# A change to a kernel

A Trainium2 kernel in raw Bass. Each change is traced through the code before it is run; then its result is given, and at the end why.

## The inputs

From the reference program:

~~~python
D_MODEL = 1024
BATCH = 1
SEQ = 512
DEPTH = 2
CHUNK = 64
N_EVEN = (DEPTH + 1) // 2
N_ODD = DEPTH // 2
EPS = 1e-6
POOL_WIDTH = D_MODEL // 2
POOL_WINDOWS = (2, 4, 8, 16)
POOL_N_GROUPS = len(POOL_WINDOWS)
POOL_GROUP = POOL_WIDTH // POOL_N_GROUPS
ATT_HEAD_DIM = 64
ATT_HEADS = (D_MODEL // 2) // ATT_HEAD_DIM
ATT_WIDTH = ATT_HEADS * ATT_HEAD_DIM
ATT_PREV_CHUNKS = 8
REL_CLIP = 256
MIX_IN = POOL_WIDTH + 3 * ATT_WIDTH
MIX_OUT = POOL_WIDTH + ATT_WIDTH
SSM_EXPAND = 2
SSM_D_INNER = SSM_EXPAND * D_MODEL
SSM_HEAD_DIM = 64
SSM_HEADS = SSM_D_INNER // SSM_HEAD_DIM
SSM_GROUPS = 8
SSM_HEADS_PER_GROUP = SSM_HEADS // SSM_GROUPS
SSM_D_STATE = 128
SSM_D_CONV = 4
SSM_CONV_DIM = SSM_D_INNER + 2 * SSM_GROUPS * SSM_D_STATE
SSM_IN = SSM_D_INNER + SSM_CONV_DIM + SSM_HEADS
DT_MIN = 0.001
DT_MAX = 0.1
MOE_GROUPS = 4
MOE_EXPERTS_PER_GROUP = 8
MOE_EXPERTS = MOE_GROUPS * MOE_EXPERTS_PER_GROUP
MOE_TOP_K = 2
MOE_D_FF = D_MODEL // 8
CTX_LEN = 256
GRID_W = 64
def setup_inputs(seed=0):
    out = dict(first_inputs(seed))
    for name, value in second_inputs(seed + 1).items():
        if name != "x":
            out[name + "_2"] = value
    return out
def setup_inputs(seed=0):
    import zlib
    import numpy as np
    out = dict(_drawn_inputs(seed))
    spreads = {}
    factors = {'rel_bias': 3.024,
     'ssm_conv_b': 3.513,
     'moe_b_group': 4.255,
     'moe_b_expert': 4.02,
     'cf_conv_b_2': 8.0,
     'cf_ln_b_2': 8.0,
     'att_sink_2': 8.0}
    for name, (base, spread) in spreads.items():
        noise = np.random.default_rng([zlib.crc32(name.encode()), seed]).standard_normal(out[name].shape)
        drawn = base * np.exp(spread * noise) if base else spread * noise
        out[name] = jnp.asarray(drawn.astype(out[name].dtype))
    for name, factor in factors.items():
        out[name] = (out[name] * factor).astype(out[name].dtype)
    return out
~~~

## The kernel

This version passes the check below. Parts that the changes do not touch are left out, as marked.

~~~python
from contextlib import ExitStack, contextmanager
import concourse.bass as bass
from concourse import mybir
F32 = mybir.dt.float32
ALU = mybir.AluOpType
ACT = mybir.ActivationFunctionType
AX = mybir.AxisListType.X
P = 128
S = 512
L = 256
D = 1024
KD = D // P
EPS = 1e-6
RING = 8
# ... lines 15 to 58 left out
class Count:
    def __init__(self, eng, key, sems, old, new):
        self.eng, self.key, self.sems, self.old, self.new = eng, key, sems, old, new
        self.n, self.local = {}, {}
        self.loop_name, self.i, self.last = None, None, None
    def landing(self, key, name):
        return self._bump(key, 16, name)
    def step(self, name=None):
        return self._bump(self.key, 1, name)
# ... lines 68 to 70 left out
        at = (key, self.loop_name, book[key])
# ... lines 72 to 77 left out
    def _value(self, at, lag=0):
# ... lines 79 to 85 left out
    def at(self, name, lag=0):
        return self._value(self.old[name], lag) if self.old else 1
    def own(self):
        return self._value(self.last)
    def doer(self, name):
        return self.sems(self.old[name][0] if self.old else self.key)
# ... lines 92 to 94 left out
        self.local, self.last = {}, None
# ... lines 96 to 102 left out
        self.last = (self.key, None, self.n.get(self.key, 0)) if self.n.get(self.key) else None
class Ring:
    def __init__(self, lane):
        self.lane, self.n, self.l, self.parts, self.cut = lane, 0, 0, [], None
    def next(self):
        if self.lane.loop_name is None:
            n = self.n
            self.n += 1
            if self.cut is None:
                return n % RING, ("use", n), self._flat(n - RING), 0
            slot = (n - self.cut) % RING2
            back = n - RING2 if n - RING2 >= self.cut else self.cut - 1 - (self.cut - 1 - slot) % RING
            return slot, ("use", n), self._flat(back), 0
        loop, l = self.lane.loop_name, self.l
        self.l += 1
        per = self.lane.old.get(("ring", loop), RING)
        back, lag = (l - RING, 0) if l >= RING else (l - RING + per, 1)
        return (self.n + l) % RING, ("use", loop, l), ("use", loop, back), lag
    def _flat(self, n):
        for start, per, count, loop in self.parts:
            if start <= n < start + per * count:
                return ("use", loop, (n - start) % per)
        return ("use", n) if n >= 0 else None
# ... lines 126 to 129 left out
    def leave(self, loop, count):
        self.lane.new[("ring", loop)] = self.l
# ... lines 132 to 134 left out
def program(nc, a, out, upto, old, new):
    ctx = ExitStack()
    with ctx:
# ... lines 138 to 147 left out
        ring = sb("ring", [P, RING, KD, P])
# ... lines 149 to 157 left out
        w_sum = ring[:, RING2:RING, :, :].rearrange("p a k n -> p (a k) n")
        AW = 29344
        arena = sb("arena", [P, AW])
# ... lines 161 to 173 left out
        tensor_done, scalar_done, vector_done, gpsimd_done = (
            sems("tensor_done"), sems("scalar_done"), sems("vector_done"), sems("gpsimd_done"))
# ... lines 176 to 188 left out
        weights_landed = [sems(f"weights_{i}") for i in range(RING)]
# ... lines 190 to 203 left out
        for _n, _w in (("zero", 1), ("one", 1), ("warm", 1), ("eps", 1), ("eps2", 1), ("mod", 96), ("mod2", 96), ("A", 8), ("A2", 8),
# ... lines 205 to 225 left out
        def bank(name):
            return psum[:, old.get(("bank", name), 0), :]
# ... lines 228 to 300 left out
        held.append([ring[:, i].rearrange("p k n -> p (k n)") for i in (RING2, RING2 + 1)]
# ... lines 302 to 304 left out
        spare_tiles = [ring[:, 0:3].rearrange("p a k n -> p (a k n)"), ring[:, 3:6].rearrange("p a k n -> p (a k n)"),
# ... lines 306 to 309 left out
        CTX_FIRST = [("att_k", 0), ("att_v", 0), ("att_q", 0)]
        CTX_LAST = [("att_q", 1), ("att_q", 2), ("att_q", 3), ("cf_g", 0), ("cf_a", 0)]
# ... lines 312 to 378 left out
        pT_context = w_sum.rearrange("p m n -> p (m n)")[:, 2 * S:4 * S].rearrange("p (a b) -> p a b", b=S)
# ... lines 380 to 421 left out
        COL = dict(ret_q=0, ret_k=512, ret_v=1024, ret_z=1536, sc_b=2048, sc_c=2560, sc_x=3072, sc_z=3584, cf_a=4096,
                   cf_g=4608, cf_z=5120, att_q=5632, att_k=6144, att_v=6272, att_z=6400, gates=6912)
        KEYS = (("att_k", 0), ("att_v", 0))
        def first_pairs(l):
            cf = lambda c: (("cf_g", l, c), ("cf_a", l, c))
            q = lambda c: (("att_q", l, c), ("att_q", l, c + 1))
            return [cf(0), q(0), cf(1), q(2), cf(2), cf(3)]
# ... lines 429 to 441 left out
        def pairs(l):
            return first_pairs(l) + late_pairs(l)
        def after(a):
            some = first_pairs(a[1]) if a[0] in ("cf_g", "att_q") else late_pairs(a[1])
# ... lines 446 to 452 left out
        def before_sums(a):
            order = [p[0] for l in range(2) for p in pairs(l) if (p[0][0] == "by") == (a[0] == "by")]
            i = order.index(a)
            return order[i - 1] if i else None
        def depth(a):
            return 2 if a[0] == "by" else 4
        def sum_tile(a):
            return by_sum if a[0] == "by" else w_sum
        def blocks(a):
            if a[0] == "att_q" or a[0] in ("cf_g", "cf_a") and not ctx_here(*a):
# ... lines 463 to 468 left out
        def cu_parts(l, c, h):
            row = cu[c][:, 15:15 + S].rearrange("p (b h n) -> p h b n", h=2, n=P)[:, h]
            return [(row, 0, 2)] + ([(cu[c][:, 15 + CO + P * h:15 + CO + P * h + P].unsqueeze(1), 2, 3)] if ctx_here("cf_g", l, c) else [])
        def half4(t, h):
            return t.rearrange("p k n -> p (k n)").rearrange("p (j h n) -> p h j n", h=2, n=P)[:, h]
        def pair_dst(a):
            n, l, c = a[0], a[1], a[2]
            return {"ret_q": (rq, ("rq", l, c)), "ret_k": (rk, ("rk", l, c)), "ret_v": (rv, ("rv", l, c)),
                    "sc_c": (sc_in[:, 0, :], ("sc_cc", l, c)), "sc_x": (sc_in[:, 1, :], ("sc_xx", l, c)),
                    "sc_b": (sc_in[:, 0, :], ("sc_bb", l, c)), "att_q": (q_[:, c % 4, :], ("q_raw", l, c))}.get(n, (None, None))
# ... lines 479 to 494 left out
        def jobname(*x):
            return ("job",) + x
# ... lines 497 to 522 left out
        def _(eng):
            pe = Count(eng, "tensor_done", sems, old, new)
# ... lines 525 to 527 left out
            def job(*name):
                name = jobname(*name)
                if pe.loop_name is None:
# ... lines 531 to 537 left out
                    if b in held:
                        eng.wait_ge(pe.doer(("free",) + held[b]), pe.at(("free",) + held[b]))
                else:
# ... lines 541 to 543 left out
                    if b in st["in"]:
                        eng.wait_ge(pe.doer(("free",) + st["in"][b]), pe.at(("free",) + st["in"][b]))
                    else:
                        last = old.get(("lastjobs", pe.loop_name), {})
                        if b in last:
                            eng.wait_ge(pe.doer(("free",) + last[b]), pe.at(("free",) + last[b], lag=1))
# ... lines 550 to 553 left out
            def take(name=None):
                slot, use, _, _ = slots.next()
                if name is not None:
                    new[("slot", name)] = slot
                    new[("use", name)] = use
                eng.wait_ge(weights_landed[slot], pe.at(("landed",) + use))
                return ring[:, slot], ("freed",) + use
# ... lines 561 to 574 left out
            def pair(a, b, src, ready=None, between=None):
                nb = blocks(a)
                wa, used_a = take(a)
                wb, used_b = take(b)
# ... lines 579 to 585 left out
                low = lambda h: lambda k: flat(T3_first[:, k, :], nb) if h and a[0] in ("cf_g", "att_q") else halved(src[:, k, :], h, nb)
                high = lambda h: lambda k: halved(src[:, kd_ + k, :], h, nb)
                total = lambda j: lambda k: flat(T_[:, j, k, :], nb)
                s = lambda j: sum_tile(a)[:, kd_ * j:kd_ * j + kd_, :]
                x, x_full = job(*b, "0")
                if ready == "m":
                    for c in range(4):
                        eng.wait_ge(vector_done, pe.at(("mrg", a[1], c)))
# ... lines 594 to 600 stand in the diff
                        eng.wait_ge(vector_done, pe.at(("mrg", a[1], c)))
                w, w_full = job(*a, "0")
                product(w, wa[:, kd_:2 * kd_, :], high(0), True, ("P2", a))
# ... lines 604 to 626 stand in the diff
                    eng.wait_ge(vector_done, pe.at(("T4", ready, a[1])))
                product(x, wb[:, kd_:2 * kd_, :], total(2), False, [x_full, used_a, used_b])
            quads = {}
            def quad_part(q, kp):
                if kp == 0:
                    quads[q] = job("quad", q)
# ... lines 633 to 650 left out
            def norm_sum(name, src_n=KD, c=False, x=True):
# ... lines 652 to 661 left out
                for k in range(src_n):
# ... lines 663 to 672 left out
                    last = [("sq_used", name, k)]
                    if k == src_n - 1:
                        last.append(bc[1] if c else bx[1])
                    mm.then_inc(tensor_done, pe.step(last))
# ... lines 677 to 846 left out
            two = {}
# ... lines 848 to 855 left out
            def pair_head(g, n):
                a_, b_ = pair_jobs(g, n)
                wa, wb = take(("wa", g, n)), take(("wb", g, n))
                x = job(*b_[1:])
                half_product(x[0], wa[0][:, 0:4, :], low(0), True, ("Q1", g, n))
                w = job(*a_[1:])
                half_product(w[0], wa[0][:, 4:8, :], high(0), True, ("Q2", g, n))
                two[g, n] = wa, wb, x
            def pair_middle(g, n, beside=None):
                sums, st_ = pair_sum_tile(g, n), "A" if g == "A" else "ssm"
                wa, wb, x = two[g, n]
                z = job("ssm_z", g, n)
                eng.wait_ge(gpsimd_done, pe.at(("S1", "ssm", g, n)))
# ... lines 869 to 871 left out
                eng.wait_ge(gpsimd_done, pe.at(("S2", "ssm", g, n)))
                eng.wait_ge(vector_done, pe.at(("T2", st_)))
                half_product(x[0], sums[:, 4:8, :], total(g, 1), False, ("Q6", g, n))
                eng.wait_ge(scalar_done, pe.at(("copy_3", "ssm", g, n)))
                eng.wait_ge(gpsimd_done, pe.at(("S4", "ssm", g, n)))
                half_product(z[0], sums[:, 8:12, :], high(1), False, ("Q3", g, n))
                eng.wait_ge(scalar_done, pe.at(("copy_2", "ssm", g, n)))
                eng.wait_ge(gpsimd_done, pe.at(("S3", "ssm", g, n)))
                eng.wait_ge(vector_done, pe.at(("T3", st_)))
                half_product(x[0], wb[0][:, 0:4, :], low(1), False, ("Q7", g, n))
                if beside:
                    beside()
            def pair_tail(g, n):
                wa, wb, x = two[g, n]
                eng.wait_ge(vector_done, pe.at(("C22", "ssm", g, n)))
                eng.wait_ge(vector_done, pe.at(("T4", "A" if g == "A" else "ssm")))
                half_product(x[0], wb[0][:, 4:8, :], total(g, 2), False, [x[1], wa[1], wb[1]])
# ... lines 889 to 921 left out
            def scoresA(h):
                po, c = 64 * (h % 2), h // 2
                eng.wait_ge(scalar_done, pe.at(("qkA", c)))
                eng.wait_ge(scalar_done, pe.at(("qkA", 4 + c)))
                for t in range(4):
                    b, full = job("scA", h, t)
                    n = P * (t + 1)
                    nc.tensor.matmul(b[:, 0:n], qk[po:po + 64, c, t * P:(t + 1) * P],
                                            qk[po:po + 64, 4 + c, 0:n], start=True, stop=True).then_inc(tensor_done, pe.step(full))
# ... lines 931 to 936 left out
            for h in range(8):
# ... lines 938 to 950 left out
                po = 64 * (h % 2)
                for t in range(4):
                    mm = nc.tensor.matmul(b[po:po + 64, t * P:S], vTok[:, t, 64 * h:64 * h + 64],
# ... lines 954 to 1074 left out
            if stage_on(6):
                eng.wait_ge(small_landed, pe.at("small"))
                for l in range(2 if upto > 6 else 1):
# ... lines 1078 to 1105 left out
                    for n, q in KEYS:
                        linear((n, l, q), h_, c=l == 1, ready=("b2", l) if n == "att_k" else None)
# ... lines 1108 to 1110 left out
                    for i, (one, two) in enumerate(first_pairs(l)):
# ... lines 1112 to 1204 left out
                    def ret_kv(h):
                        eng.wait_ge(scalar_done, pe.at(("rk_tok", l, h)))
                        eng.wait_ge(gpsimd_done, pe.at(("rv_w", l, h)))
# ... lines 1208 to 1216 left out
                    def ret_out(h):
                        eng.wait_ge(scalar_done, pe.at(("rv_tok", l, h)))
                        eng.wait_ge(vector_done, pe.at(("rsc", l, h)))
                        eng.wait_ge(gpsimd_done, pe.at(("rq_w", l, h)))
# ... lines 1221 to 1289 left out
        def _(eng):
            sp = Count(eng, "sync_none", sems, old, new)
            slots = Ring(sp)
            outstanding = {}
            def put(src, dst=None):
                slot, use, before, lag = slots.next()
# ... lines 1296 to 1298 left out
                eng.dma_start(to, src).then_inc(weights_landed[slot], sp.landing(f"weights_{slot}", ("landed",) + use))
# ... lines 1300 to 1316 left out
            def expert_put(l, *some):
                for e in some:
# ... lines 1319 to 1322 left out
                            eng.wait_ge(tensor_done, sp.at(("full",) + (jobname("ssm", 7, "z1", "x") if l else jobname("cT", KD - 1))))
                    elif e == 2:
                        eng.wait_ge(tensor_done, sp.at(("full",) + jobname("out" + "AM"[l], 0, "x")))
                    elif e == 4:
                        eng.wait_ge(tensor_done, sp.at(("full",) + jobname("quad", QUAD_MOE[l])))
                    elif e == 5:
                        eng.wait_ge(tensor_done, sp.at(("full",) + jobname("h_tok", l, 3, 1)))
# ... lines 1330 to 1334 left out
                    elif e % HELD == 4:
                        eng.dma_start(ring[:, RING2:RING2 + 2].rearrange("p s k n -> p (s k n)"), w[:, 0:2 * D]).then_inc(expert_landed[4], sp.landing("expert_4", None))
# ... lines 1337 to 1417 left out
        def _(eng):
            ac = Count(eng, "scalar_done", sems, old, new)
# ... lines 1420 to 1429 left out
            def evac(job_, out_, n=S, rows=None, name=None):
                j = jobname(*job_)
                eng.wait_ge(ac.doer(("full",) + j), ac.at(("full",) + j))
# ... lines 1433 to 1437 left out
                eng.wait_ge(tensor_done, ac.at(("full",) + j))
                act(out_, bank(j)[:, 0:n], ACT.Tanh, scale=0.5).then_inc(scalar_done, ac.step(name))
            def squares(name, src, wait, n=KD, ctxs=None, first=0):
                for k in range(first, first + n):
                    wait(k)
                    prev = sq_state["hist"]
                    if len(prev) >= 2:
                        eng.wait_ge(ac.doer(("sq_used",) + prev[-2]), ac.at(("sq_used",) + prev[-2]))
                    if n == 1 and prev:
                        eng.wait_ge(ac.doer(("sq_used",) + prev[-1]), ac.at(("sq_used",) + prev[-1]))
# ... lines 1448 to 1452 left out
            def squares_of(kind, l, first):
                squares(("b2", 1) if kind == "b2" else "fin2", lambda k: xT[:, k, :],
                        lambda k: eng.wait_ge(vector_done, ac.at(("x_new", l + 1, k))), n=2, first=first,
# ... lines 1456 to 1465 left out
                    eng.wait_ge(tensor_done, ac.at(("full",) + j))
# ... lines 1467 to 1497 left out
                    eng.wait_ge(tensor_done, ac.at(("full",) + jobname("turn", QUAD_ORDER[QUAD_ORDER.index(q) - 1])))
# ... lines 1499 to 1534 left out
                eng.wait_ge(tensor_done, ac.at(("full",) + j))
# ... lines 1536 to 1546 left out
            for h in range(8):
                for t in range(4):
                    j = jobname("ptA", h, t)
                    eng.wait_ge(tensor_done, ac.at(("full",) + j))
                    if h >= 1:
                        eng.wait_ge(tensor_done, ac.at(("full",) + jobname("oA", h - 1)))
# ... lines 1553 to 1556 left out
                po = 64 * (h % 2)
                evac(("oA", h), aT[po:po + 64, 4 + h // 2, :], rows=(po, po + 64), name=("oA_c", h))
# ... lines 1559 to 1581 left out
                        eng.wait_ge(tensor_done, ac.at(("full",) + j))
# ... lines 1583 to 1601 left out
            if stage_on(3):
# ... lines 1603 to 1611 left out
                act(dtT[0:32, 1, :], dtT[0:32, 1, :], ACT.Ln, bias=col("one", rows=32)).then_inc(scalar_done, ac.step("dt_ln"))
# ... lines 1613 to 1627 left out
                def z_gate(g, zz):
# ... lines 1629 to 1631 left out
                    eng.wait_ge(ac.doer(("full",) + j), ac.at(("full",) + j))
# ... lines 1633 to 1648 left out
                        eng.wait_ge(tensor_done, ac.at(("full",) + j))
# ... lines 1650 to 1686 left out
                eng.wait_ge(tensor_done, ac.at(("full",) + j))
# ... lines 1688 to 1699 left out
                eng.wait_ge(tensor_done, ac.at(("full",) + j))
                act(rstd[:, 0:S], bank(j), ACT.Ln, bias=col("eps2"), scale=1.0 / D).then_inc(scalar_done, ac.step(("free",) + j))
                j = jobname("ss", "fin1", "x")
                eng.wait_ge(tensor_done, ac.at(("full",) + j))
# ... lines 1704 to 1707 left out
            if stage_on(6):
# ... lines 1709 to 1714 left out
                act(col("lgt", 0, 16), col("lgt", 0, 16), ACT.Ln, bias=col("one")).then_inc(scalar_done, ac.step("lgt"))
                zn = {"n": 0}
                def z_tanh_halves(z, order):
# ... lines 1718 to 1721 left out
                    for tag in order:
                        j = jobname(*z, tag)
                        eng.wait_ge(ac.doer(("full",) + j), ac.at(("full",) + j))
                        act(halved(zt(n), int(tag), nb), flat(bank(j), nb), ACT.Tanh, scale=0.5).then_inc(scalar_done, ac.step(("zt", n, tag)))
                def copies(a, b, beside=None):
                    w = blocks(a) * P
                    last = before(a)
                    x, z = bank(jobname(*b, "0")), bank(jobname(*a, "1"))
                    eng.wait_ge(tensor_done, ac.at(("P1", a)))
                    if last:
                        eng.wait_ge(vector_done, ac.at(("C22", last)))
# ... lines 1733 to 1735 left out
                    eng.wait_ge(tensor_done, ac.at(("P6", a)))
                    if last:
                        eng.wait_ge(vector_done, ac.at(("C12", last)))
                    copy(part_sum[:, 1, 0:w], x[:, 0:w]).then_inc(scalar_done, ac.step(("copy_2", a)))
                    eng.wait_ge(tensor_done, ac.at(("P5", a)))
# ... lines 1741 to 1746 left out
                    eng.wait_ge(tensor_done, ac.at(("full",) + j))
                    copy(halved(dst, 0, nb), flat(bank(j), nb)).then_inc(scalar_done, ac.step([("free",) + j, name + ("0",)]))
                for l in range(2 if upto > 6 else 1):
# ... lines 1750 to 1755 left out
                    for (n, q), to, name in zip(KEYS, (k_raw, v_raw), ("k_raw", "v_raw")):
# ... lines 1757 to 1762 left out
                    def cf_tanh(c):
                        eng.wait_ge(vector_done, ac.at(("cu_free", l, c)))
                        for h in range(2):
                            j = jobname("cf_g", l, c, "01"[h])
                            eng.wait_ge(ac.doer(("full",) + j), ac.at(("full",) + j))
# ... lines 1768 to 1777 left out
                    if cx:
                        eng.wait_ge(vector_done, ac.at(("cu_free", 0, 0)))
                        j = jobname("cf_g", 0, 0, "c")
                        eng.wait_ge(tensor_done, ac.at(("full",) + j))
                        act(cu[0][:, 15 + CO:15 + CO + L], bank(j)[:, 0:L], ACT.Tanh, scale=0.5).then_inc(scalar_done, ac.step([("free",) + j, ("cf_t", 0, 0, "c")]))
                    for i, (one, two) in enumerate(first_pairs(l)):
                        copies(one, two, beside=v_tok_out if i == 0 else None)
                        if one[0] == "cf_g":
                            cf_tanh(one[2])
                        else:
                            evac_half(two)
# ... lines 1789 to 1803 left out
                            eng.wait_ge(tensor_done, ac.at(("full",) + j))
# ... lines 1805 to 1811 left out
                        eng.wait_ge(tensor_done, ac.at(("full",) + jn))
# ... lines 1813 to 1822 left out
                            eng.wait_ge(tensor_done, ac.at(("full",) + jobname("av", l, rounds[r - 2][0])))
# ... lines 1824 to 1827 left out
                            eng.wait_ge(tensor_done, ac.at(("full",) + jn))
# ... lines 1829 to 1845 left out
                    def ret_decay(h):
# ... lines 1847 to 1850 left out
                        else:
                            eng.wait_ge(gpsimd_done, ac.at(("rq_w", l, h - 1)))
# ... lines 1853 to 1895 left out
                    for k in range(4):
                        eng.wait_ge(vector_done, ac.at(("cf_nd", l, k)))
                        if k == 0:
                            for pn, pk in sq_state["hist"]:
                                eng.wait_ge(ac.doer(("sq_used", pn, pk)), ac.at(("sq_used", pn, pk)))
# ... lines 1901 to 1919 left out
                    def gate_tanh(m, c, i, order):
# ... lines 1921 to 1925 left out
                        for tag in order:
                            j = jobname("gate", l, c, i, tag)
                            eng.wait_ge(ac.doer(("full",) + j), ac.at(("full",) + j))
# ... lines 1929 to 1949 left out
        def _(eng):
            ve = Count(eng, "vector_done", sems, old, new)
# ... lines 1952 to 1962 left out
            def full(*name):
                j = jobname(*name)
                eng.wait_ge(ve.doer(("full",) + j), ve.at(("full",) + j))
                return bank(j), ("free",) + j
            def landed(name):
                slot = old.get(("slot", name), 0)
                eng.wait_ge(weights_landed[slot], ve.at(("landed",) + old.get(("use", name), ("use", 0))))
                return ring[:, slot]
            def w_sums(a, b):
                wa, wb = landed(a), landed(b)
                last = before_sums(a)
                kd_, to = depth(a), sum_tile(a)
# ... lines 1975 to 1980 stand in the diff
                tt(wb[:, 0:kd_, :], wa[:, 0:kd_, :], wb[:, 0:kd_, :], ALU.subtract).then_inc(vector_done, ve.step(("S3", a)))
            def w_sum_4(a, b):
                slot = old.get(("slot", a), 0)
                last = before_sums(a)
                kd_, to = depth(a), sum_tile(a)
                if last:
                    eng.wait_ge(tensor_done, ve.at(("P3", last)))
                eng.wait_ge(vector_done, ve.at(("S2", a)))
                tt(to[:, 2 * kd_:3 * kd_, :], ring[:, slot, kd_:2 * kd_, :], to[:, kd_:2 * kd_, :], ALU.subtract).then_inc(vector_done, ve.step(("S4", a)))
            def combine(a, b, mid=None, late=None):
                nb = blocks(a)
                w = nb * P
                nxt = after(a)
                dst, name = pair_dst(a)
                ja0, ja1, jb0, jb1 = jobname(*a, "0"), jobname(*a, "1"), jobname(*b, "0"), jobname(*b, "1")
                eng.wait_ge(tensor_done, ve.at(("P2", a)))
                eng.wait_ge(scalar_done, ve.at(("copy_1", a)))
                if a[0] == "ret_q" and a[2]:
                    eng.wait_ge(gpsimd_done, ve.at(("rq_w", a[1], a[2] - 1)))
                to = flat(bank(ja0), nb) if dst is None else halved(dst, 0, nb)
                tt(to, flat(bank(ja0), nb), flat(part_sum[:, 0, :], nb), ALU.add).then_inc(vector_done, ve.step(
# ... lines 2002 to 2008 stand in the diff
                dst_b, name_b = pair_dst(b)
                to = flat(bank(jb1), nb) if dst_b is None else halved(dst_b, 1, nb)
                tt(to, flat(bank(jb0), nb), flat(part_sum[:, 0, :], nb), ALU.add).then_inc(vector_done, ve.step(
                    [("C22", a), ("full",) + jb1 if dst_b is None else name_b + ("1",)]))
                if late:
                    late()
                eng.wait_ge(tensor_done, ve.at(("P3", a)))
# ... lines 2016 to 2022 stand in the diff
                back = lambda x: x.rearrange("p (j r) -> p r j", r=4)
                if q < 6:
                    tt(back(col("mod", 16 * q, 16)), b[:, 0:16].rearrange("p (r j) -> p r j", j=4),
                       back(V("ada_b", 16 * q, 16)), ALU.add).then_inc(vector_done, ve.step([free, ("quad", q)]))
                    return
                bv = b[:, 0:32].rearrange("p (r v j) -> p r v j", v=2, j=4)
# ... lines 2029 to 2059 left out
            v.memset(col("one"), 1.0).then_inc(vector_done, ve.step())
# ... lines 2061 to 2071 left out
            eng.wait_ge(tensor_done, ve.at(("full",) + jobname("xT", KD - 1)))
# ... lines 2073 to 2078 left out
            def half_sums(to, st_):
                tt(to[:, 0], half(0, 1), half(0, 0), ALU.subtract).then_inc(vector_done, ve.step(("T1", st_)))
                eng.wait_ge(vector_done, ve.own())
                tt(to[:, 1], half(4, 1), to[:, 0], ALU.subtract).then_inc(vector_done, ve.step(("T2", st_)))
                eng.wait_ge(vector_done, ve.own())
                tt(to[:, 2], half(4, 0), to[:, 1], ALU.subtract).then_inc(vector_done, ve.step(("T4", st_)))
            def half_sum_3(st_):
                tt(half(0, 1), half(4, 1), half(0, 1), ALU.subtract).then_inc(vector_done, ve.step(("T3", st_)))
# ... lines 2087 to 2105 left out
            eng.wait_ge(tensor_done, ve.at(("full",) + jobname("inA", 1, "x")))
# ... lines 2107 to 2109 left out
            def pooling(g):
# ... lines 2111 to 2126 left out
                tt(other[:, 0:16], other[:, 16:32], src[:, 16:32], ALU.subtract).then_inc(vector_done, ve.step())
                stt(other[:, 32:16 + S], cur[:, 32:16 + S], 1.0 / WIN[g], src[:, 32:16 + S], ALU.mult, ALU.subtract).then_inc(vector_done, ve.step())
# ... lines 2129 to 2149 left out
                        eng.wait_ge(tensor_done, ve.at(("full",) + jobname("ptA", h - 2, t)))
# ... lines 2151 to 2188 left out
            def route(l):
# ... lines 2190 to 2200 left out
                tt(r1[:, :, 0:4], G, bc(m, 4), ALU.subtract).then_inc(vector_done, ve.step())
# ... lines 2202 to 2235 left out
                tt(rs_[:, 4, :], rs_[:, 3, :], rs_[:, 2, :], ALU.subtract).then_inc(vector_done, ve.step(("top2", l)))
# ... lines 2237 to 2258 left out
                tt(e_col[0:32, 3:4], e_col[0:32, 2:3], e_col[0:32, 1:2], ALU.subtract).then_inc(vector_done, ve.step())
# ... lines 2260 to 2277 left out
                tt(in_one[:, :, :], passed[:, :, 0:STEPS], passed[:, :, 1:STEPS + 1], ALU.subtract).then_inc(vector_done, ve.step())
# ... lines 2279 to 2357 left out
            if stage_on(3):
# ... lines 2359 to 2377 left out
                            eng.wait_ge(tensor_done, ve.at(("full",) + jobname("cb", g - 1, 3)))
# ... lines 2379 to 2412 left out
                def arg(h, t):
# ... lines 2414 to 2417 left out
                    ts(g_seg[:, h % 4, SOFF[t]:SOFF[t] + S - t * P], acs_b[:, h % 2, t * P:S],
                       dtTok[:, t, 32 + h:33 + h], 0.0, ALU.subtract, ALU.min).then_inc(vector_done, ve.step(("arg", h)))
# ... lines 2420 to 2468 left out
                        eng.wait_ge(tensor_done, ve.at(("full",) + jobname("ssm", 0, "z1", "x")))
# ... lines 2470 to 2558 left out
            if stage_on(6):
# ... lines 2560 to 2562 left out
                stt(col("lg", 0, 16), col("small", 0, 16), 0.0, col("lgt", 0, 16), ALU.min, ALU.subtract).then_inc(vector_done, ve.step())
# ... lines 2564 to 2581 left out
                for l in range(2 if upto > 6 else 1):
# ... lines 2583 to 2585 left out
                    if l:
                        modulated(("b2", l), V("norm_w_2", 8 * l, 8), M2(1, 0, 8), lambda k: M2(0, k), lambda k: xT[:, k, :],
                                  ctx_part=(M2(1, 0, 8, 1), lambda k: M2(0, k, 1, 1)))
                    lo0, lo1 = half4(hT[:, 0:4, :], 0), half4(hT[:, 0:4, :], 1)
                    hi0, hi1 = half4(hT[:, 4:8, :], 0), half4(hT[:, 4:8, :], 1)
                    rows_of = lambda j: T_sum[:, j].rearrange("p k (b n) -> p (k b) n", n=P)
                    eng.wait_ge(vector_done, ve.own())
# ... lines 2593 to 2602 stand in the diff
                            v.memset(cu[c][:, o:o + 15], 0.0).then_inc(vector_done, ve.step([("cu_free", l, c)]))
                    if cx:
                        x_between()
                    cw = lambda k, c: V(f"cf_conv_w_2{'ab'[l]}", 4 * k + c)
                    def glu(c):
                        for h in (1, 0):
                            eng.wait_ge(scalar_done, ve.at(("cf_t", l, c, "01"[h])))
# ... lines 2610 to 2629 left out
                    eng.wait_ge(ve.doer(("sq_used", ("b2", l), KD - 1)), ve.at(("sq_used", ("b2", l), KD - 1)))
# ... lines 2631 to 2642 left out
                    first = first_pairs(l)
# ... lines 2644 to 2648 left out
                    combine(*first[0], late=rotate_k)
                    glu(0)
                    taps(3)
                    combine(*first[1], mid=lambda: taps(3))
                    taps(4 if cx else 7)
                    combine(*first[2], mid=lambda: taps(6 if cx else 3), late=lambda: (rotate_q(0), rotate_q(1)))
                    glu(1)
                    taps(3 if cx else 1)
                    combine(*first[3], mid=lambda: taps(3))
                    taps(4 if cx else 7)
                    combine(*first[4], mid=lambda: taps(6 if cx else 3), late=lambda: (rotate_q(2), rotate_q(3)))
                    glu(2)
                    taps(3 if cx else 1)
                    combine(*first[5], mid=lambda: taps(6 if cx else 5), late=lambda: taps(3))
                    glu(3)
                    rounds = [(n, j) for n in x_tiles(l) for j in range(2)]
                    def att_max(r, n, j):
# ... lines 2666 to 2670 left out
                            eng.wait_ge(tensor_done, ve.at(("full",) + jobname("pt2", l, *rounds[r - 3], 4)))
# ... lines 2672 to 2689 left out
                        tt(col("stat", 16 * q + 12, 4), sink, col("stat", 16 * q, 4), ALU.subtract).then_inc(vector_done, ve.step(("nm2", l, n, j)))
# ... lines 2691 to 2706 left out
                    for r, (n, j) in enumerate(rounds):
# ... lines 2708 to 2719 left out
                        if r + 2 == len(rounds):
                            w_sums(*todo[0])
                            eng.wait_ge(tensor_done, ve.at(("full",) + jobname("pt2", l, n, j, 4)))
                            tt(rows_of(0), lo1, lo0, ALU.subtract).then_inc(vector_done, ve.step(("T1", "h", l)))
                            eng.wait_ge(vector_done, ve.own())
                            tt(rows_of(1), hi1, rows_of(0), ALU.subtract).then_inc(vector_done, ve.step(("T2", "h", l)))
                    zn["n"] += 4
                    eng.wait_ge(tensor_done, ve.at(("full",) + jobname("att_z", l, *z_parts(l, len(rounds) - 2)[0])))
                    tt(lo1, hi1, lo1, ALU.subtract).then_inc(vector_done, ve.step(("T3", "h", l)))
                    eng.wait_ge(vector_done, ve.own())
                    tt(rows_of(2), hi0, rows_of(1), ALU.subtract).then_inc(vector_done, ve.step(("T4", "h", l)))
                    eng.wait_ge(tensor_done, ve.at(("full",) + jobname("av", l, rounds[-1][0])))
                    w_sum_4(*todo[0])
# ... lines 2733 to 2801 left out
                    def ret_center(h):
                        for tag, o, w in parts(cx):
                            b, free = full("rm", l, h, tag)
                            stt(rnd[:, o:o + w], b[:, 0:w], 1.0 / P, ro[:, o:o + w], ALU.mult, ALU.subtract).then_inc(vector_done, ve.step([free, ("rnd", l, h, tag)]))
# ... lines 2806 to 2837 left out
                    def cf_center():
                        banks = [(o, w) + full("lm", l, tag) for tag, o, w in parts(cx, CO)]
                        for k in range(4):
                            for o, w, b, free in banks:
                                t_ = br[:, 8 + k, o:o + w]
                                stt(t_, b[:, 0:w], 1.0 / (4 * P), t_, ALU.mult, ALU.subtract).then_inc(vector_done, ve.step([("cf_nd", l, k)] + ([free] if k == 3 else [])))
# ... lines 2844 to 2877 left out
                    def merged_sums(k0, k1):
                        eng.wait_ge(vector_done, ve.own())
                        tt(part(1, k0, k1), side(4 + k0, 4 + k1, 1), part(0, k0, k1), ALU.subtract).then_inc(vector_done, ve.step(("T2", "m", l)))
                        tt(side(k0, k1, 1), side(4 + k0, 4 + k1, 1), side(k0, k1, 1), ALU.subtract).then_inc(vector_done, ve.step(("T3", "m", l)))
                        eng.wait_ge(vector_done, ve.own())
                        tt(part(2, k0, k1), side(4 + k0, 4 + k1, 0), part(1, k0, k1), ALU.subtract).then_inc(vector_done, ve.step(("T4", "m", l)))
                    def branch_sums(i):
# ... lines 2885 to 2889 left out
                        tt(to(0), at(0, 1), at(0, 0), ALU.subtract).then_inc(vector_done, ve.step())
                        eng.wait_ge(vector_done, ve.own())
                        tt(to(1), at(2, 1), to(0), ALU.subtract).then_inc(vector_done, ve.step(("T2", ("by", i), l)))
                        tt(at(0, 1), at(2, 1), at(0, 1), ALU.subtract).then_inc(vector_done, ve.step(("T3", ("by", i), l)))
                        eng.wait_ge(vector_done, ve.own())
                        tt(to(2), at(2, 0), to(1), ALU.subtract).then_inc(vector_done, ve.step(("T4", ("by", i), l)))
                    n = 0
                    w_sums(*todo[19])
                    w_sum_4(*todo[19])
                    for i in BY_ORDER:
                        branch_sums(i)
                        for c in (0, 2, 4, 6):
# ... lines 2902 to 2904 left out
                            if n == 30:
                                full("gate", l, 7, i, "0")
                                tt(part(0, 0, 4), side(0, 4, 1), side(0, 4, 0), ALU.subtract).then_inc(vector_done, ve.step(("T1", "m", l)))
# ... lines 2908 to 2956 left out
        def _(eng):
            po = Count(eng, "gpsimd_done", sems, old, new)
            g_ = nc.gpsimd
            def moe(l):
                token_limit, pair_limit, row_limit = eng.to_reg(S - 1), eng.to_reg(2 * S - 1), eng.to_reg(EXPERTS * P - 1)
                def fetch(i):
                    if i >= DEEP:
                        eng.wait_ge(tensor_done, po.at(("rows_used", l, i - DEEP)))
                    s, q = ORDER[i], i % DEEP
                    eng.indirect_dma_start(rows[:, q, :], None, h_dram[l],
                                           bass.IndirectOffsetOnAxis(ap=pair_u[:, 0, s:s + 1], axis=0), bounds_check=token_limit,
                                           oob_is_err=False).then_inc(rows_landed[q], po.landing(f"rows_{q}", ("rows", l, i)))
                def spare(j):
                    if j >= 2:
                        eng.wait_ge(tensor_done, po.at(("step_done", l, STATIC + j - 2)))
                    elif j:
                        eng.wait_ge(tensor_done, po.at(("full",) + jobname("h_tok", l, 3, 1)))
                        eng.wait_ge(vector_done, po.at(("w_slot", l)))
                        if l == 0:
                            g_.memset(spare_tiles[2], 0.0).then_inc(gpsimd_done, po.step())
                            g_.memset(spare_tiles[3], 0.0).then_inc(gpsimd_done, po.step("spare_clear"))
                            eng.wait_ge(gpsimd_done, po.at("spare_clear"))
                    else:
                        eng.wait_ge(tensor_done, po.at(("full",) + jobname("quad", QUAD_MOE[l])))
                    for h in range(2):
                        q = 2 * (j % 2) + h
                        eng.indirect_dma_start(spare_tiles[q], None, a[f"moe_w_{l}"].rearrange("e p n -> (e p) n"),
                                               bass.IndirectOffsetOnAxis(ap=spare_u[:, 2 * j + h:2 * j + h + 1], axis=0),
                                               bounds_check=row_limit,
                                               oob_is_err=False).then_inc(spare_landed[q], po.landing(f"spare_{q}", ("spare", l, j, h)))
                eng.wait_ge(h_rows_stored, 64 * (l + 1))
                eng.wait_ge(vector_done, po.at(("token_u", l)))
                for i in range(DEEP):
                    fetch(i)
                eng.wait_ge(vector_done, po.at(("spare_u", l)))
# ... lines 2992 to 2995 left out
                for i in range(STEPS):
# ... lines 2997 to 2999 left out
                    eng.wait_ge(vector_done, po.at(("y_rows", l, i)))
                    eng.indirect_dma_start(y_dram[l], bass.IndirectOffsetOnAxis(ap=pair_u[:, 1, s:s + 1], axis=0),
                                           y_rows[:, q, :], None, bounds_check=pair_limit,
                                           oob_is_err=False).then_inc(y_stored[q], po.landing(f"y_stored_{q}", ("y_out", l, i)))
                    if s >= STATIC and s + 2 < STEPS:
                        spare(s + 2 - STATIC)
            def pair_sums(g, n):
                to = pair_sum_tile(g, n)
                slot = [old.get(("slot", (w, g, n)), 0) for w in ("wa", "wb")]
                for w, s_ in zip(("wa", "wb"), slot):
                    eng.wait_ge(weights_landed[s_], po.at(("landed",) + old.get(("use", (w, g, n)), ("use", 0))))
                wa, wb = ring[:, slot[0]], ring[:, slot[1]]
                used = pair_before(g, n, 2)
                if used:
                    for q in ("Q5", "Q6", "Q3"):
                        eng.wait_ge(tensor_done, po.at((q,) + used))
                g_.tensor_tensor(to[:, 0:4, :], wb[:, 0:4, :], wb[:, 4:8, :], ALU.add).then_inc(gpsimd_done, po.step(("S1", "ssm", g, n)))
                eng.wait_ge(gpsimd_done, po.own())
                g_.tensor_tensor(to[:, 4:8, :], to[:, 0:4, :], wa[:, 0:4, :], ALU.subtract).then_inc(gpsimd_done, po.step(("S2", "ssm", g, n)))
                eng.wait_ge(gpsimd_done, po.own())
                g_.tensor_tensor(to[:, 8:12, :], wa[:, 4:8, :], to[:, 4:8, :], ALU.subtract).then_inc(gpsimd_done, po.step(("S4", "ssm", g, n)))
                g_.tensor_tensor(wb[:, 0:4, :], wa[:, 0:4, :], wb[:, 0:4, :], ALU.subtract).then_inc(gpsimd_done, po.step(("S3", "ssm", g, n)))
# ... lines 3022 to 3031 left out
            def query_decay(l, h):
                eng.wait_ge(vector_done, po.at(("rq", l, h)))
                eng.wait_ge(scalar_done, po.at(("q_decay", l, h)))
                if h:
                    eng.wait_ge(tensor_done, po.at(("ro_done", l, h - 1)))
                for d in range(2):
                    g_.tensor_tensor(rq_w[:, d, :, :], rq[:, 0:S].rearrange("p (t n) -> p t n", n=P),
                                     q_decay[:, d, :].unsqueeze(1).broadcast_to([P, 4, P]), ALU.mult).then_inc(gpsimd_done, po.step(("rq_w", l, h)))
            def value_decay(l, h):
                eng.wait_ge(scalar_done, po.at(("rv_tok", l, h)))
                eng.wait_ge(vector_done, po.at(("wc", l)))
                if h:
# ... lines 3044 to 3051 stand in the diff
def host_constants():
    import numpy as np
    p = np.arange(P)[:, None]
    t = {}
    t["ident"] = np.eye(P)
    t["causal"] = (np.arange(P)[None, :] >= p) * 1.0
# ... lines 3058 to 3137 left out
~~~

## The check

Each version is built for the chip and then run in the instruction-level simulator with its race detector on. The run must end, and the outputs must be finite and agree with the reference within bounds. A version can fail by a data race, a semaphore race, a deadlock, NaN or inf, wrong values, a read of memory that it has not written, or a refusal by the build. The simulator fills memory that was never written with NaN and refuses most reads of bytes that still belong to an earlier tile.

## Change 1, to the kernel above

~~~diff
--- before.py
+++ after.py
@@ -594,7 +594,7 @@
                 product(x, wa[:, 0:kd_, :], low(0), True, ("P1", a))
                 if ready == "m":
                     z, z_full = job(*a, "1")
-                    eng.wait_ge(vector_done, pe.at(("S1", a)))
+                    eng.wait_ge(pe.doer(("S1", a)), pe.at(("S1", a)))
                     eng.wait_ge(vector_done, pe.at(("T1", ready, a[1])))
                     product(z, s(0), total(0), True, ("P5", a))
                     for c in range(4, 8):
@@ -604,23 +604,23 @@
                 if between:
                     between()
                 eng.wait_ge(scalar_done, pe.at(("copy_1", a)))
-                eng.wait_ge(vector_done, pe.at(("S2", a)))
+                eng.wait_ge(pe.doer(("S2", a)), pe.at(("S2", a)))
                 if ready:
                     eng.wait_ge(vector_done, pe.at(("T2", ready, a[1])))
                 product(x, s(1), total(1), False, ("P6", a))
                 if ready != "m":
                     z, z_full = job(*a, "1")
-                    eng.wait_ge(vector_done, pe.at(("S1", a)))
+                    eng.wait_ge(pe.doer(("S1", a)), pe.at(("S1", a)))
                     product(z, s(0), total(0), True, ("P5", a))
                 if pair_dst(b)[0] is None:
                     job(*b, "1")
                 eng.wait_ge(scalar_done, pe.at(("copy_2", a)))
-                eng.wait_ge(vector_done, pe.at(("S3", a)))
+                eng.wait_ge(pe.doer(("S3", a)), pe.at(("S3", a)))
                 if ready:
                     eng.wait_ge(vector_done, pe.at(("T3", ready, a[1])))
                 product(x, wb[:, 0:kd_, :], low(1), False, ("P7", a))
                 eng.wait_ge(scalar_done, pe.at(("copy_3", a)))
-                eng.wait_ge(vector_done, pe.at(("S4", a)))
+                eng.wait_ge(pe.doer(("S4", a)), pe.at(("S4", a)))
                 product(z, s(2), high(1), False, ("P3", a))
                 eng.wait_ge(vector_done, pe.at(("C22", a)))
                 if ready:
@@ -1975,6 +1975,7 @@
                 if last:
                     eng.wait_ge(tensor_done, ve.at(("P5", last)))
                     eng.wait_ge(tensor_done, ve.at(("P6", last)))
+                    eng.wait_ge(ve.doer(("S4", last)), ve.at(("S4", last)))
                 tt(to[:, 0:kd_, :], wb[:, 0:kd_, :], wb[:, kd_:2 * kd_, :], ALU.add).then_inc(vector_done, ve.step(("S1", a)))
                 eng.wait_ge(vector_done, ve.own())
                 tt(to[:, kd_:2 * kd_, :], to[:, 0:kd_, :], wa[:, 0:kd_, :], ALU.subtract).then_inc(vector_done, ve.step(("S2", a)))
@@ -2002,7 +2003,7 @@
                     [("C11", a), ("full",) + ja0 if dst is None else ("free",) + ja0]))
                 if mid:
                     mid()
-                if nxt:
+                if nxt and nxt[0][0] not in ("cf_g", "att_q"):
                     w_sums(*nxt)
                 eng.wait_ge(tensor_done, ve.at(("P7", a)))
                 eng.wait_ge(scalar_done, ve.at(("copy_3", a)))
@@ -2016,7 +2017,7 @@
                 to = flat(bank(ja1), nb) if dst is None else halved(dst, 1, nb)
                 tt(to, flat(bank(ja1), nb), flat(part_sum[:, 1, :], nb), ALU.add).then_inc(vector_done, ve.step(
                     [("C12", a)] + ([("full",) + ja1] if dst is None else [("free",) + ja1, name])))
-                if nxt:
+                if nxt and nxt[0][0] not in ("cf_g", "att_q"):
                     w_sum_4(*nxt)
             def quad_add(q):
                 b, free = full("turn", q)
@@ -2593,10 +2594,8 @@
                     tt(rows_of(0), lo1, lo0, ALU.subtract).then_inc(vector_done, ve.step(("T1", "first", l)))
                     eng.wait_ge(vector_done, ve.own())
                     tt(rows_of(1), hi1, rows_of(0), ALU.subtract).then_inc(vector_done, ve.step(("T2", "first", l)))
-                    eng.wait_ge(tensor_done, ve.at(("full",) + jobname("att_k", l, 0, "x")))
-                    w_sums(*first_pairs(l)[0])
                     tt(T3_first.rearrange("p k (b n) -> p (k b) n", n=P), hi1, lo1, ALU.subtract).then_inc(vector_done, ve.step(("T3", "first", l)))
-                    w_sum_4(*first_pairs(l)[0])
+                    eng.wait_ge(vector_done, ve.at(("T2", "first", l)))
                     tt(rows_of(2), hi0, rows_of(1), ALU.subtract).then_inc(vector_done, ve.step(("T4", "first", l)))
                     for c in range(4):
                         for o in (0, 15 + S) + ((15 + CO + L,) if cx else ()):
@@ -3044,8 +3043,30 @@
                     eng.wait_ge(tensor_done, po.at(("kv_done", l, h - 1)))
                 for d, t0, t1, c in ((0, 0, 4, 0), (1, 0, 5, 2), (0, 4, 5, 1), (0, 5, 6, 0), (1, 5, 6, 3)):
                     g_.tensor_scalar(rv_w[:, t0:t1, P * d:P * d + P], rv_tok[:, t0:t1, :], col("wc", 4 * c + h), None, ALU.mult).then_inc(gpsimd_done, po.step(("rv_w", l, h)))
+            def first_sums(a, b):
+                slot = [old.get(("slot", w), 0) for w in (a, b)]
+                for w, s_ in zip((a, b), slot):
+                    eng.wait_ge(weights_landed[s_], po.at(("landed",) + old.get(("use", w), ("use", 0))))
+                wa, wb = ring[:, slot[0]], ring[:, slot[1]]
+                last = before_sums(a)
+                if last:
+                    eng.wait_ge(tensor_done, po.at(("P5", last)))
+                    eng.wait_ge(tensor_done, po.at(("P6", last)))
+                    eng.wait_ge(po.doer(("S4", last)), po.at(("S4", last)))
+                else:
+                    eng.wait_ge(tensor_done, po.at(("full",) + jobname("att_k", 0, 0, "x")))
+                g_.tensor_tensor(w_sum[:, 0:4, :], wb[:, 0:4, :], wb[:, 4:8, :], ALU.add).then_inc(gpsimd_done, po.step(("S1", a)))
+                eng.wait_ge(gpsimd_done, po.own())
+                g_.tensor_tensor(w_sum[:, 4:8, :], w_sum[:, 0:4, :], wa[:, 0:4, :], ALU.subtract).then_inc(gpsimd_done, po.step(("S2", a)))
+                g_.tensor_tensor(wb[:, 0:4, :], wa[:, 0:4, :], wb[:, 0:4, :], ALU.subtract).then_inc(gpsimd_done, po.step(("S3", a)))
+                if last:
+                    eng.wait_ge(tensor_done, po.at(("P3", last)))
+                eng.wait_ge(gpsimd_done, po.at(("S2", a)))
+                g_.tensor_tensor(w_sum[:, 8:12, :], wa[:, 4:8, :], w_sum[:, 4:8, :], ALU.subtract).then_inc(gpsimd_done, po.step(("S4", a)))
             if stage_on(6):
                 for l in range(2 if upto > 6 else 1):
+                    for one, two in first_pairs(l):
+                        first_sums(one, two)
                     for h in range(4):
                         query_decay(l, h)
                         value_decay(l, h)
~~~

### Trace

1. The diff, hunk by hunk.
- Tensor `pair`: the waits on S1, S2, S3 and S4 take their semaphore from `pe.doer(...)` instead of the fixed `vector_done`.
- `w_sums`: adds a wait for `("S4", last)` with its doer.
- `combine`: skips `w_sums(*nxt)` and `w_sum_4(*nxt)` when the next pair starts with `cf_g` or `att_q`.
- Vector, stage 6: drops the wait for `att_k` "x" and the sums of `first_pairs(l)[0]`. Adds a wait for T2 before T4.
- Gpsimd: adds `first_sums` on `w_sum` rows 0:12 and the ring slots. It is called for six pairs per `l`, before `query_decay`.

2. Is each S name produced once, and by the engine waited on? `first_pairs(l)` holds six pairs: cf 0, q 0, cf 1, q 2, cf 2, cf 3. Vector used to make the first explicitly and the next five through `combine`. Both paths are now off for those names, and gpsimd makes all six. `todo[0]` still gets its explicit `w_sums` in the attention loop and its `w_sum_4` after it; later late pairs keep `combine`. `doer` reads `self.old[name][0]`, the key of whichever engine stepped the name, so tensor waits on `gpsimd_done` for first pairs and on `vector_done` for late ones. Every S1 to S4 wait in `pair` is converted in both branches.

3. First trip, l=0, pair (`cf_g`,0,0)/(`cf_a`,0,0). `before_sums` gives None, so gpsimd waits for both landings and for `("full", att_k 0 0 x)`. That is the same gate vector had. `w_sum` is ring slots RING2 and up, which expert weights occupied earlier. Their readers are matmuls issued before att_k, and the Trainium skill says matmuls complete in program order. The att_k count therefore covers them.

4. Inside a trip. S1 writes rows 0:4 and S2 reads them after `po.own()`. S3 overwrites `wb[:, 0:4]`, which S1 read; the own wait after S1 closes that. S4 reads rows 4:8 and waits for S2. S2 and S3 both only read `wa`. All operands are SBUF fp32 of 4x128 per partition, and `tensor_tensor` with subtract already runs on gpsimd in `pair_sums`. The Trainium skill warns that consecutive Pool instructions are no barrier between Q7 cores, but each dependent step here has a semaphore wait.

5. Middle trip, l=0, pair 3 (`att_q` 2, 3); last is (`cf_g`,0,1). S1 overwrites rows 0:4, read by P5(last); S2 overwrites rows 4:8, read by P6(last) and by S4(last). All three are waited on. S4 overwrites rows 8:12, read by P3(last), which is waited on just before. No reader is left uncovered: S2(last), which also read rows 0:4, comes before S4(last).

6. Can the slot be refilled under a gpsimd read? Sync refills after "freed", stepped by the final product. Tensor has by then waited for S1 to S4 of this pair, which cover every gpsimd read of `wa` and `wb`. The next landing on that semaphore also cannot come before gpsimd's landing wait has passed.

7. Last trip and the handover to vector. After pair 5, `w_sums(*todo[0])` waits for P5 and P6 of pair 5, and now for S4 of pair 5, whose read of rows 4:8 sits on another engine. `w_sum_4(*todo[0])` waits for P3. `pT_context` is floats 1024 to 2048 of `w_sum`, so it overlaps rows 8:12. Its contents come out of attention, which tensor issues after P3 of pair 5, itself after S4. The writer's own line is left out, but its transposes follow P3 on tensor.

8. The l=1 entry. There `last` is the final non-`by` late pair of layer 0, made by vector. Gpsimd waits for its P5, P6, S4 and later P3. The att_k wait of l=1 is gone. Is something else in `w_sum` then? The printed user is attention context, earlier than that final late pair, and `by` pairs use `by_sum`. No printed line puts another reader there.

9. Deadlock? Gpsimd's pair i needs P3 of pair i-1, and tensor's pair i needs S of pair i, so the chain runs forward. `query_decay` and `value_decay` now come behind six sums, and their results are asked for only by the retention work (`rq_w` in `combine` of `ret_q`), which is late. At l=1 gpsimd waits for the layer 0 tail, after all its layer 0 decays have been issued. `w_sums` waiting for S4(last) on vector is met too: that `w_sum_4` is issued at the end of the preceding `combine`, or is gpsimd's.

10. The waits that left with the vector block. T4 reads `rows_of(1)` from T2; the old own wait inside `w_sums` covered it, and the new T2 wait does now. T3 reads only `hi1` and `lo1`, settled before T1. T3_first and T_sum row 2 no longer follow att_k. Their readers on tensor at l=0 belong to layer 0 pairs, and before l=1 vector has needed `x_new`, which comes from products after those. att_k reads `h_`, which T3 and T4 do not write. The place of T3_first and of `cu` in memory is left out.

11. Did tensor rely on S1 from vector to mean T1? In the first pair P6 waits for T2, which itself followed an own wait on T1, before P5 reads `total(0)`. P7 waits for T3 and the last product for T4. Later pairs sit behind these in tensor's program order.

12. Did the removed `w_sums` in `combine` serve vector's own hazards? C11, C22 and C12 write different places and read banks and `part_sum` under tensor and scalar waits. `glu` consumes results through `full` or `cf_t` names. `rotate_q` and `taps` have bodies left out. Nothing printed leaves a read uncovered.

13. Weighing. The riskiest new access is the cross-engine overwrite of `w_sum` rows 4:8 at the handover from gpsimd to vector; the added `ve.doer(("S4", last))` wait closes it, and its mirror in `first_sums` closes the return. The arithmetic is unchanged. What remains is an unseen alias or an implicit own wait in the omitted bodies. The forecast is that the version passes.

Verdict before the run: it passes the check (chance of passing: 82 in 100).

### Result

The version passed the check. It also gave the right result on a Trainium2 chip.

## Why change 1 passed

A near version failed with a data race:

~~~text
RaceCondition: Single-core race (core 0)
READ(arena) without proper synchronization with prior op WRITE(arena) which is DVE instruction #1286, but this READ is only synchronized with DVE instructions through #1285.
Prior Instruction I-20301 : DVE TensorTensor wait:S[vector_done]>=1285 out=[dt.float32@arena_set+26272:[[29344, 128], [1, 1536]]] in=[dt.float32@hT_set+3200:[[6144, 128], [256, 12], [1, 128]], dt.float32@arena_set+24736:[[29344, 128], [1, 1536]]] op=AluOpType.subtract  update:S[vector_done]++1
[cut]
~~~

From that version to this one:

~~~diff
--- before.py
+++ after.py
@@ -1976,4 +1976,5 @@
                     eng.wait_ge(tensor_done, ve.at(("P5", last)))
                     eng.wait_ge(tensor_done, ve.at(("P6", last)))
+                    eng.wait_ge(ve.doer(("S4", last)), ve.at(("S4", last)))
                 tt(to[:, 0:kd_, :], wb[:, 0:kd_, :], wb[:, kd_:2 * kd_, :], ALU.add).then_inc(vector_done, ve.step(("S1", a)))
                 eng.wait_ge(vector_done, ve.own())
@@ -2595,4 +2596,5 @@
                     tt(rows_of(1), hi1, rows_of(0), ALU.subtract).then_inc(vector_done, ve.step(("T2", "first", l)))
                     tt(T3_first.rearrange("p k (b n) -> p (k b) n", n=P), hi1, lo1, ALU.subtract).then_inc(vector_done, ve.step(("T3", "first", l)))
+                    eng.wait_ge(vector_done, ve.at(("T2", "first", l)))
                     tt(rows_of(2), hi0, rows_of(1), ALU.subtract).then_inc(vector_done, ve.step(("T4", "first", l)))
                     for c in range(4):
@@ -3051,4 +3053,5 @@
                     eng.wait_ge(tensor_done, po.at(("P5", last)))
                     eng.wait_ge(tensor_done, po.at(("P6", last)))
+                    eng.wait_ge(po.doer(("S4", last)), po.at(("S4", last)))
                 else:
                     eng.wait_ge(tensor_done, po.at(("full",) + jobname("att_k", 0, 0, "x")))
~~~

The weakest place is the block where the vector's `w_sums` and `w_sum_4` calls were removed. T4, `tt(rows_of(2), hi0, rows_of(1), ...)`, reads what T2 wrote. Before change 1, `w_sums` stood between them, and its `eng.wait_ge(vector_done, ve.own())` after S1 also covered the earlier T2. With that block gone, the last own wait stands before T2 and covers nothing later than T1. Now `eng.wait_ge(vector_done, ve.at(("T2", "first", l)))` orders T4.

The near version lacks that line. Its message names the write as DVE #1286: a subtract that waits for 1285, with inputs hT+3200 and arena+24736, and output arena+26272. That is T2: 3200 = 4·768 + 128 is `hi1`, and the two arena tiles, 1536 apart, are `rows_of(0)` and `rows_of(1)`. The reader is cut. T4 is the one printed read of `rows_of(1)` that had no wait on T2 (tensor's P6 waits for it), and it was synchronized only through #1285, which is T1. The rule: a same-engine read-after-write on the vector queue needs a wait or an explicit drain; the Trainium skill's VectorE page says that the DRAIN after every DVE op does not make one safe.

The two S4 waits were added at the same time, but the message says nothing of them. The gpsimd one can matter only at l=1: P5 and P6 do not imply the vector's S4 of the last layer 0 pair. Whether the landing waits there already imply it depends on left-out lines. Leaving it out alone is not run.

The trace in hindsight. The forecast was right. Step 10 decided it: it found that T4 lost the own wait inside `w_sums` and that "the new T2 wait does now" cover it.

Step 13 is false where it says "the added `ve.doer(("S4", last))` wait closes it" of the gpsimd-to-vector handover. `combine(*first[5])` already waits for P3 of pair 5, and tensor issues P3 only after waiting for S4. Its riskiest place should have been T2 to T4. Step 2 is false where it says "later late pairs keep `combine`": `w_sums(*todo[19])` and `w_sum_4(*todo[19])` are printed as explicit calls. Step 9 likewise leaves out the explicit `w_sum_4(*todo[0])` as a source of S4 on vector. Neither slip changes the forecast, since these calls stay on vector and come before the waits on them.

Steps 3, 7, 8, 10 and 12 rest in part on left-out lines (earlier ring users, the `pT_context` writer, other `w_sum` readers, placement, `rotate_q` and `taps`). The pass settles these doubts for the simulator. The chip result was also right.

To carry over. When a block moves from the vector queue to another engine, list the own waits inside it and check every conflicting pair left behind on the vector queue, overwrites included, such as the read-after-write from T2 to T4 here. For each added cross-engine wait, check whether an earlier wait on that queue already implies it.
